# A change to a kernel

A Trainium2 kernel in Tile. Each change is traced through the code before it is run; then its result is given, and at the end why.

## The inputs

From the reference program:

~~~python
D_MODEL = 1024
BATCH = 1
SEQ = 256
DEPTH = 1
MEM_TOKENS = 256
EPS = 1e-6
MLA_HEADS = 8
MLA_NOPE = 64
MLA_ROPE = 32
MLA_V = 64
MLA_Q_RANK = 256
MLA_KV_RANK = 128
ROPE_BASE = 10000.0
Q_BLOCK = 128
HY_WIDTH = D_MODEL - MLA_HEADS * MLA_V
HY_ORDER = 2
HY_DIRS = 2
HY_BANDS = 16
HY_EMB = 1 + 2 * HY_BANDS
HY_FFN = 64
HY_TARGET = 1e-2
HY_FAST_PCT = 0.3
HY_SLOW_PCT = 1.5
OFF_Q = 0
OFF_KV = OFF_Q + MLA_Q_RANK
OFF_KR = OFF_KV + MLA_KV_RANK
OFF_HY = OFF_KR + MLA_ROPE
IN_COLS = OFF_HY + 3 * HY_WIDTH
MEM_HEADS = 4
MEM_HEAD_DIM = D_MODEL // MEM_HEADS
N_GROUPS = 4
EXPERTS_PER_GROUP = 8
TOP_K_IN_GROUP = 2
D_EXPERT = 256
D_MIX = D_MODEL
D_LRU = D_MIX // 2
D_ATTN = D_MIX - D_LRU
N_LRU_BLOCKS = 8
LRU_BLOCK = D_LRU // N_LRU_BLOCKS
CONV_WIDTH = 4
LRU_C = 8.0
N_HEADS = 8
HEAD_DIM = D_ATTN // N_HEADS
MOBA_BLOCK = 256
MOBA_TOPK = 3
Q_CHUNK = 32
REL_BUCKETS = 32
REL_MAX_DIST = 128
N_EXPERTS = N_GROUPS * EXPERTS_PER_GROUP
EXPERT_TOPK = 2
MOE_ROWS = 128
N_MOD = 6
def setup_inputs(seed=0):
    out = dict(first_inputs(seed))
    for name, value in second_inputs(seed + 1).items():
        if name != "x":
            out[name + "_2"] = value
    return out
def setup_inputs(seed=0):
    import zlib
    import numpy as np
    out = dict(_drawn_inputs(seed))
    spreads = {}
    factors = {'q_norm_g': 2.975,
     'hy_freq': 5.737,
     'attn_out_g': 3.166,
     'hy_out_g': 2.954,
     'cross_norm_g': 8.0,
     'mem_norm_g': 5.685,
     'ffn_norm_g': 3.702,
     'b_route_group': 7.656,
     'b_route_expert': 4.25,
     'final_norm_g': 20.798,
     'b_ada_2': 3.617,
     'conv_b_2': 8.0,
     'w_gate_a_2': 3.259,
     'b_gate_a_2': 64.0,
     'b_gate_x_2': 23.312,
     'rel_bias_2': 2.814,
     'norm_lru_g_2': 94.589,
     'norm_attn_g_2': 79.118,
     'ln1_b_2': 2.69,
     'b_router_group_2': 38.42,
     'b_router_expert_2': 60.756,
     'ln2_b_2': 2.76}
    for name, (base, spread) in spreads.items():
        noise = np.random.default_rng([zlib.crc32(name.encode()), seed]).standard_normal(out[name].shape)
        drawn = base * np.exp(spread * noise) if base else spread * noise
        out[name] = __import__('jax').numpy.asarray(drawn.astype(out[name].dtype))
    for name, factor in factors.items():
        out[name] = (out[name] * factor).astype(out[name].dtype)
    return out
~~~

## The kernel

This version passes the check below. Parts that the changes do not touch are left out, as marked.

~~~python
import math
from contextlib import ExitStack
import numpy as np
import concourse.bass as bass
import concourse.tile as tile
from concourse import mybir
F32 = mybir.dt.float32
F32R = mybir.dt.float32r
BF16 = mybir.dt.bfloat16
I32 = mybir.dt.int32
AF = mybir.ActivationFunctionType
ALU = mybir.AluOpType
AX = mybir.AxisListType
PSUM = bass.MemoryType.PSUM
P = 128
S = 256
D = 1024
# ... lines 18 to 27 stand in the diff
def _pc_layout():
    off = 0
# ... lines 30 to 60 left out
    for j in (0, 1, 3, 4):
        add(f"mod{j}", 8)
    for j in (3, 4):
        add(f"mod{j}p", 8)
    return off
NPC = _pc_layout()
CS = {"ident": (0, 128), "ones": (128, 128), "tri": (256, 128), "iota": (384, 128), "iota8": (512, 8), "onec": (520, 8),
      "iota1": (528, 128), "trii": (656, 32), "anti": (688, 128)}
NCS = 816
def _col(v):
    return np.ascontiguousarray(np.asarray(v).reshape(-1, P).T)
def _consts():
    f32 = np.float32
    cs = np.zeros((P, NCS), f32)
    cs[:, 0:128] = np.eye(P)
    cs[:, 128:256] = 1.0
# ... lines 77 to 79 left out
    half = 16
# ... lines 81 to 89 left out
    cs[:, 512:520] = np.arange(8)[None] - 8.0
    cs[:, 520:528] = 1.0
    cs[:, 528:656] = np.arange(1, P + 1)[None]
    cs[:32, 656:688] = np.triu(np.ones((32, 32)))
    cs[:, 688:816] = np.eye(P)[::-1]
    t = np.arange(S, dtype=np.float64)
    th = 2 * np.pi * np.mod(np.outer(t, 2 * np.arange(P) + 1), 1024) / 1024
    ff = np.concatenate([np.cos(th), -np.sin(th)], 1)
    ffp = np.ascontiguousarray(ff.reshape(P, 2, 2, P)).astype(f32)
# ... lines 99 to 106 left out
    negt = np.ascontiguousarray((-t01).reshape(P, 2))
# ... lines 108 to 112 left out
    oh = np.zeros((33, 384), f32)
# ... lines 114 to 124 left out
    cs, rope, ffp, ggp, zt, negt, oh = _consts()
# ... lines 126 to 206 left out
    w2 = g["w_in_2"][0]
# ... lines 208 to 222 left out
class Kern:
    def __init__(self, tc, d, ctx):
        self.tc, self.nc, self.d = tc, tc.nc, d
        self.cst = ctx.enter_context(tc.tile_pool(name="cst", bufs=1))
        self.sm = ctx.enter_context(tc.tile_pool(name="sm", bufs=2))
        self.psp = ctx.enter_context(tc.tile_pool(name="psp", bufs=1, space=PSUM))
        self.rings, self.turn, self.nsplit = [], 0, 0
    def open_ring(self, ctx, name, bufs, side="left"):
# ... lines 231 to 237 stand in the diff
        return self.psp.tile([P, 512], F32, tag="pq", name=name, bufs=3)
    def big(self, i, name, dt=F32):
# ... lines 240 to 254 stand in the diff
    def p(self, name, i=0, n=1):
        o, _ = PC[name]
        return self.pc[:, o + i : o + i + n]
    def mm(self, out, lhsT, rhs, start, stop):
        return self.nc.tensor.matmul(out, lhsT, rhs, start=start, stop=stop)
# ... lines 260 to 266 left out
        return self.nc.tensor.transpose(out, in_, self.c("ident")[:n, :n])
    def rsqrt(self, src, mul, add, n, name):
        V = self.nc.vector
        v = self.sm.tile([P, n], F32, tag=f"rv{n}", name=name + "v")
        V.tensor_scalar(v, src, float(mul), float(add), ALU.mult, ALU.add)
        ih = self.sm.tile([P, n], I32, tag=f"ri{n}", name=name + "i")
        V.tensor_scalar(ih, v.bitcast(I32), 1, None, ALU.logical_shift_right)
        yi = self.sm.tile([P, n], I32, tag=f"ry{n}", name=name + "y", bufs=6)
# ... lines 275 to 283 stand in the diff
        for t in range(TT):
# ... lines 285 to 295 stand in the diff
            self.mm(out[:, t : t + 1], sq[:, t * P : (t + 1) * P], self.c("onec")[:, 0:1], True, True)
    def split(self, wt, half, pool):
        src = wt[:, half * 1024 : (half + 1) * 1024]
        hi, lo = (pool.tile([P, 1024], F32R, tag="w" + n, name="w" + n, bufs=3) for n in ("hi", "lo"))
        self.nc.scalar.copy(hi, src)
        self.nsplit += 1
        eng = self.nc.gpsimd if self.nsplit % 3 == 0 else self.nc.vector
        eng.tensor_tensor(lo, src, hi.bitcast(F32), ALU.subtract)
        return hi, lo
    def split_act(self, ps, hi, lo, scale, bias=None):
        A, V = self.nc.scalar, self.nc.vector
        if bias is None:
            A.activation(hi, ps, AF.Copy, scale=scale)
            V.scalar_tensor_tensor(lo, ps, scale, hi.bitcast(F32), ALU.mult, ALU.subtract)
# ... lines 310 to 314 left out
    def gemm_t(self, wt, src, pool, between=None):
        ph = self.ps()
        for half in range(2):
            if half and between is not None:
                between()
            hi, lo = (z.rearrange("p (k c) -> p k c", k=4) for z in self.split(wt, half, pool))
# ... lines 321 to 326 left out
    def gemm_tok(self, srcT, wsrc, ks, pool, k0=0, between=None, apart=0):
        pm = [[(self.pq if 2 * t + n < apart else self.ps)(f"pm{t}{n}") for n in range(2)] for t in range(TT)]
        for c, sw in enumerate(wsrc):
            if c == 1 and between is not None:
                between()
            wt = self.w(sw)
            for kk in range(2):
                hi, lo = self.split(wt, kk, pool)
                k = 2 * c + kk
                for t in range(TT):
                    toks = slice(t * P, (t + 1) * P)
                    for n in range(2):
                        cols = slice(n * 512, (n + 1) * 512)
                        self.mm3(pm[t][n], (srcT[0][:, k0 + k, toks], srcT[1][:, k0 + k, toks]), (hi[:, cols], lo[:, cols]), k == 0, k == ks - 1)
        return pm
    def softmax_rows(self, ps, out, scale=None):
# ... lines 343 to 345 left out
        nc.vector.tensor_reduce(nm, pv, AX.X, ALU.max, negate=True)
        if scale is not None:
            nc.vector.tensor_tensor(nm, nm, scale, ALU.mult)
        sm = self.sm.tile([P, TT], F32, tag="smx", name="smx", bufs=4)
        for t in range(TT):
# ... lines 351 to 358 stand in the diff
            for qt in range(TT):
                self.tr(ps[:, kt * S + qt * P : kt * S + (qt + 1) * P], p[:, qt, kt * P : (kt + 1) * P])
        self.nc.scalar.copy(pt.rearrange("p a b -> p (a b)"), ps)
    def halves(self, b):
        return b.rearrange("p (k t) -> p k t", k=KD)
    def phase_a(self, c1, c2, after_first_part):
        nc, d, tc = self.nc, self.d, self.tc
        V, A, G = nc.vector, nc.scalar, nc.gpsimd
        pl = c1.enter_context(tc.tile_pool(name="pa1", bufs=1))
        pr = c2.enter_context(tc.tile_pool(name="pa", bufs=1, side="right"))
        def L(shape, name, dt=F32, tag=None, bufs=1):
            return pl.tile(shape, dt, tag=tag or name, name=name, bufs=bufs)
        def R(shape, name, dt=F32, tag=None, bufs=1):
            return pr.tile(shape, dt, tag=tag or name, name=name, bufs=bufs)
        def big(i, name, dt=F32):
            return pr.tile([P, 2048], dt, tag=f"q{i}", name=name)
# ... lines 375 to 385 left out
        dec, hw3 = big(0, "dec"), big(2, "hw3")[:65, :]
        nc.sync.dma_start(hw3, d["hw3"])
        nc.sync.dma_start(dec, d["decay"].to_broadcast([P, 2048]))
        ff, gg = L([P, 2, 2, P], "ff"), L([P, 2, 2, P], "gg")
        rope = L([P, 3 * S], "rope")
# ... lines 391 to 397 stand in the diff
        def sines(ps_in, b, f, out):
# ... lines 399 to 412 left out
        ph = self.ps()
# ... lines 414 to 420 left out
        sqx = self.halves(big(3, "sqx"))
        A.activation(sqx, xt, AF.Square)
        ut = L([P, 12, S], "ut")
        def hyena_in(c, base, ph=None):
# ... lines 425 to 437 left out
        phs = [self.gemm_t(win[0], xs, pr)]
        ph = self.ps()
# ... lines 440 to 447 stand in the diff
        phs.append(self.gemm_t(win[1], xs, pr))
        rxb = L([P, S], "rxb")
        pb = self.ps()
        self.bcast(pb, rx)
# ... lines 452 to 461 left out
        ph = phs[2]
        for k in range(2):
            A.activation(qg[:, k, :], ph[:, k * S : (k + 1) * S], AF.Copy, scale=self.p("qg", k))
        A.activation(sq.rearrange("p a b -> p (a b)"), ph, AF.Square)
        V.tensor_tensor(sq[:, 0, :], sq[:, 0, :], sq[:, 1, :], ALU.add)
# ... lines 467 to 475 stand in the diff
                V.tensor_tensor(ex[:, q * 512 : (q + 1) * 512], ph, ex[:, q * 512 : (q + 1) * 512], ALU.mult)
            e4 = ex.rearrange("p (o r c) -> p o r c", o=2, r=2)
# ... lines 478 to 482 left out
        ph = self.gemm_t(win[3], xs, pr)
# ... lines 484 to 486 left out
        for n in range(2):
            for ri, src in ((0, ke), (1, ko)):
# ... lines 489 to 491 left out
                od = L([P, HY], "od")
# ... lines 493 to 495 left out
        pcol = self.ps("pcol")
# ... lines 497 to 520 left out
        mixh, mixl = xh, xl
        accs = {}
# ... lines 523 to 577 left out
        pb = self.ps()
# ... lines 579 to 608 left out
        mraw, sqm = mm_[:, 0], mm_[:, 1]
        nc.sync.dma_start(mraw, d["memt"].rearrange("p k t -> p (k t)"))
        memt = self.halves(mraw)
# ... lines 612 to 618 left out
        def flip(e):
# ... lines 620 to 622 left out
        def values(h, pts):
# ... lines 624 to 627 left out
            squares(po[:, :S], "a", h == 0)
# ... lines 629 to 640 stand in the diff
            if h + 2 < 8:
                es.append(scores(h + 2))
            pts.append(flip(es[h]))
            if h % 2:
                values(h - 1, pts[h - 1 :])
# ... lines 646 to 664 stand in the diff
                    V.scalar_tensor_tensor(xs_, pm[t][n], r[:, t : t + 1], xs_, ALU.mult, ALU.add)
        mk = self.halves(big(2, "mk"))
        def mem_keys(c):
# ... lines 668 to 682 stand in the diff
        mv = big(0, "mv").rearrange("p (t d) -> p t d", t=TT)
        pm = self.gemm_tok((mh, ml), [d["wmv"][c] for c in range(4)], KD, pr)
# ... lines 685 to 712 left out
        pm = None
# ... lines 714 to 720 left out
        pm = self.gemm_tok((oh_, ol_), [d["wmo"][c] for c in range(4)], KD, pr)
# ... lines 722 to 725 left out
    def transposed(self, src, dst, affine, plain=None):
        A = self.nc.scalar
# ... lines 728 to 744 left out
    def conditioning(self):
        nc, d = self.nc, self.d
        G = nc.gpsimd
        sc = self.cst.tile([P, KD], F32, name="sc")
# ... lines 749 to 754 left out
        for j in MODS:
            pm = self.ps("pada")
            for k in range(KD):
                if k % 2 == 0:
                    wt = self.ada_tiles.pop(0)
                for q in range(4):
                    rows = slice(32 * q, 32 * q + 32)
# ... lines 762 to 764 left out
                    self.mm(pm[rows, :256], cz[:, k, :], wt[:, c0 : c0 + 256], j not in GATES and k == 0, k == KD - 1)
                if k in (1, 3, 5):
                    yield
            part = self.scratch("part")
# ... lines 769 to 782 stand in the diff
    def filler(self, n):
        for _ in range(n):
            self.ada_load(1)
            self.ada_run(1)
    def mod(self, j):
        return self.modd[j : j + 1, :]
    def mod_cols(self, t, j, natural):
        src = self.mod(j)
# ... lines 791 to 799 left out
        ohb = pool.tile([33, 384], F32, tag="od", name="ohb")
# ... lines 801 to 803 left out
        ph = self.ps()
# ... lines 805 to 809 left out
    def before_b(self, pool):
        nc, d = self.nc, self.d
# ... lines 812 to 822 stand in the diff
        V.tensor_scalar(self.sc1, self.sc1, 1.0, None, ALU.add)
        base = self.bdd[0:8, 0:384]
        flip = self.big(1, "flip").rearrange("p (b h k) -> p b h k", b=2, h=8)
# ... lines 826 to 837 stand in the diff
        V.tensor_tensor(s_, ab, lam, ALU.min)
        A.activation(s_, s_, AF.Exp)
# ... lines 840 to 844 left out
        for j in range(15, 0, -2):
            V.tensor_tensor(pl, pl, s2, ALU.mult)
            V.tensor_scalar(pl, pl, 1.0 / j, None, ALU.add)
        V.tensor_tensor(pl, pl, s_, ALU.mult)
        V.tensor_scalar(ab, ab, 0.0, None, ALU.max)
# ... lines 850 to 855 stand in the diff
        for t in range(TT):
            st = self.sm.tile([P, 2, 6], F32, tag="bst", name="bst", bufs=2)
            for i in range(2):
                V.bn_stats(st[:, i, :], src[:, t, i * 512 : (i + 1) * 512])
# ... lines 860 to 862 left out
        V = self.nc.vector
# ... lines 864 to 869 left out
    def phase_b(self, poolx, pool):
        nc, d = self.nc, self.d
        V, A, G = nc.vector, nc.scalar, nc.gpsimd
        x, n = self.x, self.tokens(self.big(2, "nb"))
        bt, sn8 = self.bt, self.sn8
        def T(shape, name, dt=F32, tag=None, bufs=1):
# ... lines 876 to 890 stand in the diff
        ms, va = v[:, 0:TT], v[:, TT:]
        V.tensor_tensor(ms, sb[:, :, 0], sb[:, :, 1], ALU.add)
        V.tensor_scalar(ms, ms, 1.0 / D, EPS, ALU.mult, ALU.add)
        mv = self.sm.tile([P, TT, 2], F32, tag="mv", name="mvb", bufs=2)
# ... lines 895 to 897 left out
        rf = self.rsqrt(v, 1.0, 0.0, 2 * TT, "rb")
        r, f = rf[:, 0:TT], rf[:, TT:]
        ra = self.sm.tile([P, TT], F32, name="ra")
        V.tensor_scalar(ra, r, ALPHA, None, ALU.mult)
# ... lines 902 to 909 stand in the diff
        qk = X([P, 2, 4, S], "qk")
# ... lines 911 to 915 left out
        accs = {}
# ... lines 917 to 924 left out
        def scores(h):
            i, j = divmod(h, 2)
            rows = slice(64 * j, 64 * j + 64)
# ... lines 928 to 982 left out
        xc = T([P, 4, S], "xc")
# ... lines 984 to 998 left out
        gate_in(0)
# ... lines 1000 to 1007 stand in the diff
        av, th = T([P, 4, S], "av"), T([P, 4, S], "th")
        V.tensor_tensor(rg, rg, sn8.rearrange("p (i o) -> p i o", o=1).broadcast_to([P, 4, S]), ALU.mult)
        A.activation(th, rg, AF.Tanh, scale=-1.0)
        A.activation(av, rg, AF.Exp)
# ... lines 1012 to 1028 left out
        def project(half, key, between=None, apart=0):
            pm = self.gemm_tok((mgh, mgl), [d["wout2"][2 * half + c] for c in range(2)], 4, pool, 4 * half, between, apart)
            pcol = self.ps("bcol")
            self.colsum(pcol[:, 0:2], accs[key])
            r = self.rsqrt(pcol[:, 0:2], 1.0 / 512, LN_EPS, 2, "r" + key)
            for t in range(TT):
                for q in range(2):
                    cols = slice(q * 512, (q + 1) * 512)
                    y = T([P, 512], "thy", bufs=2)
                    V.scalar_tensor_tensor(y, pm[t][q], r[:, t : t + 1], g1[:, cols], ALU.mult, ALU.mult)
                    G.tensor_tensor(x[:, t, cols], x[:, t, cols], y, ALU.add)
# ... lines 1040 to 1046 stand in the diff
        self.norm_affine(x, ln1g, ln1b)
        mv = self.stats(x, "mvn")
        r = self.rsqrt(mv[:, :, 1], 1.0, LN_EPS, TT, "ln2")
        self.n = self.tokens(self.big(2, "nm"))
        for t in range(TT):
            V.tensor_scalar(self.n[:, t, :], x[:, t, :], mv[:, t, 0:1], r[:, t : t + 1], ALU.subtract, ALU.mult)
    def last(self, out):
        nc, x = self.nc, self.x
        V = nc.vector
        for i in range(2):
            for t in range(TT):
                cols = slice(i * 512, (i + 1) * 512)
                (nc.gpsimd if t else V).tensor_tensor(self.acc[:, t, cols], self.acc[:, t, cols], self.g2[:, cols], ALU.mult)
                V.scalar_tensor_tensor(x[:, t, cols], x[:, t, cols], ALPHA, self.acc[:, t, cols], ALU.mult, ALU.add)
        self.norm_affine(x, self.ln2g, self.ln2b)
# ... lines 1062 to 1068 stand in the diff
        with ExitStack() as ctx:
            pool = ctx.enter_context(self.tc.tile_pool(name="moe", bufs=1, side="right", reuse_waits="tile"))
            def T(shape, name, dt=F32, tag=None, bufs=1):
                return pool.tile(shape, dt, tag=tag or name, name=name, bufs=bufs)
# ... lines 1073 to 1081 stand in the diff
                for j in range(2):
                    for t in range(TT):
                        k = 2 * kk + j
                        self.tr(ph[:, j * S + t * P : j * S + (t + 1) * P], n[:, t, k * P : (k + 1) * P])
                dst = nt[:, 2 * kk : 2 * kk + 2, :].rearrange("p j t -> p (j t)")
                if kk % 2:
# ... lines 1088 to 1097 stand in the diff
            hi = T([P, TT, KD, P], "hi", F32R)
            lo = T([P, TT, KD, P], "lo", F32R)
            def s4(name, *shape):
                return T([P, TT, *shape], name)
            def first(diff, io, name):
# ... lines 1103 to 1107 left out
                oh = s4(name + "o", sh[2])
# ... lines 1109 to 1147 left out
            pr = self.ps("prank")
            tri, ones = self.c("tri"), self.c("ones")
            self.mm(pr[:, 0:32], tri, me[:, 0], True, True)
            self.mm(pr[:, 32:64], ones, me[:, 0], True, False)
# ... lines 1152 to 1162 stand in the diff
            V.tensor_reduce(pg, gex, AX.X, ALU.add)
# ... lines 1164 to 1169 left out
            V.tensor_tensor(wc[:, :, 1:2], wc[:, :, 0:1], ex, ALU.mult)
            w8, w8b = s4("w8", 8), s4("w8b", 8)
            V.tensor_tensor(w8, o1, bc(wc[:, :, 0:1], [P, TT, 8]), ALU.mult)
# ... lines 1173 to 1179 stand in the diff
            def gather(oh, xe, width):
                per = 512 // width
                for kk in range(0, KD, per):
                    pg_ = self.ps("pga")
                    for j in range(per):
                        k = kk + j
                        i = 0
                        for t in range(TT):
                            for part in (hi, lo):
                                self.mm(pg_[:, j * width : (j + 1) * width], part[:, t, k, :], oh[:, t, :], i == 0, i == 3)
                                i += 1
                    for k in range(kk, kk + per):
                        g, pk = gp[:, k : k + 1], pg_[:, (k - kk) * width : (k - kk + 1) * width]
                        if k % 2 and bp is None:
                            A.activation(xe[:, k, :], pk, AF.Copy, scale=g)
                        elif k % 2:
                            A.activation(xe[:, k, :], pk, AF.Identity, scale=g, bias=bp[:, k : k + 1])
                        elif bp is None:
                            V.tensor_scalar(xe[:, k, :], pk, g, None, ALU.mult)
                        else:
                            V.tensor_scalar(xe[:, k, :], pk, g, bp[:, k : k + 1], ALU.mult, ALU.add)
# ... lines 1201 to 1209 left out
            def hidden(xe, gu, ws, rows, tag=""):
                pgu = self.ps("pgu")
                for part, ws_ in enumerate(gu):
                    for k in range(KD):
                        for e, wt in enumerate(ws_):
                            self.mm(pgu[64 * e : 64 * e + 64, part * 256 : part * 256 + 256], xe[:, k, 64 * e : 64 * e + 64],
                                    wt[:, k * 256 : (k + 1) * 256], k == 0, k == KD - 1)
                sl = T([P, 256], "sl")
                A.activation(sl[:rows], pgu[:rows, 0:256], AF.Silu)
                hw = T([P, 2, P], "hw" + tag, bufs=1 if tag else 2)
                V.scalar_tensor_tensor(hw[:rows], pgu[:rows, 256:512].rearrange("p (q j) -> p j q", j=2), ws[:rows],
                                       sl[:rows].rearrange("p (q j) -> p j q", j=2), ALU.mult, ALU.mult)
                return hw
# ... lines 1223 to 1231 left out
                    py = self.ps("py")
# ... lines 1233 to 1253 left out
            def prepare(quad):
                oh = T([P, TT, S], "oh", F32R, bufs=2)
                ohw = T([P, TT, S], "ohw", bufs=2)
                for t in range(TT):
                    e4 = rank[:, t, 4 * quad : 4 * quad + 4].rearrange("p (e o) -> p e o", o=1)
# ... lines 1259 to 1268 stand in the diff
                oh = T([P, TT, 64], "oh", F32R, bufs=2)
                ohw = T([P, TT, 64], "ohv")
                for t in range(TT):
                    hit = [T([P, 64], f"hit{c}") for c in range(2)]
                    for c in range(2):
                        V.tensor_scalar(hit[c], iota1[:, 0:64], ovs[:, v, t, c : c + 1], wc[:, t, c : c + 1], ALU.is_equal, ALU.mult)
                    V.tensor_tensor(ohw[:, t], hit[0], hit[1], ALU.add)
# ... lines 1276 to 1286 stand in the diff
            V.tensor_scalar(nov, cnt, 64.0, None, ALU.is_gt)
# ... lines 1288 to 1314 left out
            for v in range(8):
                V.tensor_scalar(ovs[:, v], ov, 64.0 * v, None, ALU.subtract)
            n_ov = nc.values_load(ovi[0:1, 8:9], min_val=0, max_val=31, skip_runtime_bounds_check_because="clamped")
# ... lines 1318 to 1333 stand in the diff
                        cur = overflow(v, None)
                        scatter(*todo)
                        todo = cur
            used = [list(r["used"]) for r in self.rings]
# ... lines 1338 to 1346 left out
def build(tc, d, out, stop=None):
    nc = tc.nc
    with ExitStack() as ctx:
        K = Kern(tc, d, ctx)
        T = lambda shape, name: K.cst.tile(shape, F32, name=name)
        K.cs, K.pc = T([P, NCS], "cs"), T([P, NPC], "pc")
        K.x = T([P, TT, D], "x")
        nc.sync.dma_start(K.pc, d["pc"])
        def pool(c, name, side="left"):
            return c.enter_context(tc.tile_pool(name=name, bufs=1, side=side, reuse_waits="tile"))
        def done(name):
            if stop == name:
                nc.sync.dma_start(out.rearrange("(t p) d -> p t d", p=P), K.x)
            return stop == name
        K.open_ring(ctx, "ring1", 4)
# ... lines 1362 to 1369 stand in the diff
            nc.vector.tensor_tensor(w, w, g.rearrange("p (k o) -> p k o", o=1).broadcast_to([P, KD, 36]), ALU.mult)
        def router_weights():
            for i, sfx in enumerate(("", "2")):
                nc.gpsimd.dma_start(br[i], d["br" + sfx].to_broadcast([P, 36]))
                nc.gpsimd.dma_start(wr[i], d["wr" + sfx])
            gained(wr[0], K.p("ffng", 0, 8))
        K.router_weights = router_weights
        ctx2 = ctx.enter_context(ExitStack())
        with ExitStack() as c2:
# ... lines 1379 to 1391 stand in the diff
                K.mod_cols(t, j, natural)
            sh2, sc2, sh2p, sc2p = K.mods
            for t in (sc2, sc2p):
# ... lines 1395 to 1398 left out
            row = K.sm.tile([1, 36], F32, name="srow")
            nc.vector.tensor_copy(row, ph[0:1, 0:36])
            K.mm(ph[:, 64:100], K.c("ones")[0:1, :], row, True, True)
# ... lines 1402 to 1425 stand in the diff
    from concourse.bass_utils import run_bass_kernel_spmd
# ... lines 1427 to 1434 left out
~~~

## The check

Each version is built for the chip and then run in the instruction-level simulator with its race detector on. The run must end, and the outputs must be finite and agree with the reference within bounds. A version can fail by a data race, a semaphore race, a deadlock, NaN or inf, wrong values, a read of memory that it has not written, or a refusal by the build. The simulator fills memory that was never written with NaN and refuses most reads of bytes that still belong to an earlier tile. Tile gives a tile its slot at its first write; tiles of one tag take their slots in the order in which the code first writes them, while other ready work may be reordered; a deadlock over slots is found when the kernel is built.

## Change 1, to the kernel above

~~~diff
--- before.py
+++ after.py
@@ -18,10 +18,11 @@
 TT = S // P
 KD = D // P
 EPS = 1e-6
-MODS = (0, 1, 3, 2, 4, 5)
+MODS = (0, 1, 5, 3, 2, 4)
 GATES = (2, 5)
 LN_EPS = 1e-5
 HY = 512
+LATE = 7
 NE = 32
 ALPHA = 2.0 ** 0.25
 PC = {}
@@ -231,7 +232,7 @@
         pool = ctx.enter_context(self.tc.tile_pool(name=name, bufs=bufs, side=side, reuse_waits="tile"))
         ring = {"pool": pool, "used": [-1] * bufs, "next": 0, "name": name}
         self.rings.append(ring)
-        ctx.callback(self.rings.remove, ring)
+        ctx.callback(lambda: self.rings.remove(ring))
     def ps(self, name="ps"):
         return self.psp.tile([P, 512], F32, tag="ps", name=name, bufs=5)
     def pq(self, name):
@@ -240,15 +241,17 @@
         return self.cst.tile([P, 2048], dt, tag=f"b{i}", name=name)
     def tokens(self, b):
         return b.rearrange("p (t d) -> p t d", t=TT)
-    def w(self, src, name="w", among=None, but=()):
-        ring = min((r for r in self.rings if r["name"] in (among or r["name"]) and r["name"] not in but), key=lambda r: r["used"][r["next"]])
-        ring["used"][ring["next"]] = self.turn
-        ring["next"] = (ring["next"] + 1) % len(ring["used"])
-        self.turn += 1
-        t = ring["pool"].tile([P, 2048], F32, tag="w", name=name)
+    def w(self, src, name="w", among=None, but=(), late=0):
+        t = self.slot(name, among, but, late)
         n = src.shape[1]
         self.nc.sync.dma_start(t[:, :n], src)
         return t
+    def slot(self, name, among=None, but=(), late=0):
+        ring = min((r for r in self.rings if r["name"] in (among or r["name"]) and r["name"] not in but), key=lambda r: r["used"][r["next"]])
+        ring["used"][ring["next"]] = self.turn + late
+        ring["next"] = (ring["next"] + 1) % len(ring["used"])
+        self.turn += 1
+        return ring["pool"].tile([P, 2048], F32, tag="w", name=name)
     def c(self, name):
         o, n = CS[name]
         return self.cs[:, o : o + n]
@@ -275,9 +278,15 @@
         V.tensor_scalar(yi, ih, -1.0, 1597463007.0, ALU.mult, ALU.add)
         y = yi.bitcast(F32)
         a = self.sm.tile([P, n], F32, tag=f"ra{n}", name=name + "a")
+        if n <= 2:
+            V.tensor_scalar(v, v, -0.5, None, ALU.mult)
         for _ in range(3):
-            V.tensor_tensor(a, y, y, ALU.mult)
-            V.scalar_tensor_tensor(a, a, -0.5, v, ALU.mult, ALU.mult)
+            if n <= 2:
+                for i in range(n):
+                    V.scalar_tensor_tensor(a[:, i : i + 1], y[:, i : i + 1], v[:, i : i + 1], y[:, i : i + 1], ALU.mult, ALU.mult)
+            else:
+                V.tensor_tensor(a, y, y, ALU.mult)
+                V.scalar_tensor_tensor(a, a, -0.5, v, ALU.mult, ALU.mult)
             V.scalar_tensor_tensor(y, a, 1.5, y, ALU.add, ALU.mult)
         return y
     def bcast(self, ps_out, col):
@@ -285,11 +294,11 @@
             dg = self.sm.tile([P, P], F32, tag="diag", name="dg", bufs=2)
             self.nc.vector.tensor_scalar(dg, self.c("ident"), col[:, t : t + 1], None, ALU.mult)
             self.mm(ps_out[:, t * P : (t + 1) * P], self.c("ones"), dg, True, True)
-    def sumsq(self, src, name):
+    def sumsq(self, src, name, junk):
         o = self.sm.tile([P, TT], F32, tag="ssq", name=name, bufs=4)
-        for t in range(TT):
-            j = self.sm.tile([P, D], BF16, tag="junk", name="junk", bufs=1)
-            self.nc.scalar.activation(j, src[:, t, :], AF.Square, accum_out=o[:, t : t + 1])
+        junk = self.tokens(junk)
+        for t in range(TT):
+            self.nc.scalar.activation(junk[:, t, :], src[:, t, :], AF.Square, accum_out=o[:, t : t + 1])
         return o
     def colsum(self, out, sq):
         for t in range(TT):
@@ -351,8 +360,7 @@
             nc.scalar.activation(out[:, t, :], pv[:, t, :], AF.Exp, bias=nm[:, t : t + 1],
                                  scale=1.0 if scale is None else scale[:, t : t + 1], accum_out=sm[:, t : t + 1])
         nc.vector.reciprocal(sm, sm)
-        for t in range(TT):
-            nc.vector.tensor_scalar(out[:, t, :], out[:, t, :], sm[:, t : t + 1], None, ALU.mult)
+        nc.gpsimd.tensor_tensor(out, out, sm.rearrange("p (t o) -> p t o", o=1).broadcast_to([P, TT, S]), ALU.mult)
     def probs_t(self, p, pt):
         ps = self.pq("pst")
         for kt in range(TT):
@@ -391,7 +399,7 @@
         nc.sync.dma_start(ff, d["ff"])
         win.append(self.w(d["win"][3]))
         nc.sync.dma_start(rope, d["rope"])
-        self.scratch = lambda name: L([P, 512], name, tag="od")
+        self.scratch = lambda name: L([P, 256], name, tag="od")
         self.ada, self.ada_tiles, self.ada_next = self.conditioning(), [], 0
         filler = self.filler
         self.ada_run(1)
@@ -440,8 +448,9 @@
         self.mm(ph[:64, :S], hw2, h1, True, True)
         G.memset(h2[64:65, :], 1.0)
         sines(ph[:64, :S], "hb2", "hf1", h2[:64, :])
-        sxk = L([P, S], "sxk", tag="sqt", bufs=2)
-        V.tensor_reduce(sxk, sqx.rearrange("p k t -> p t k"), AX.X, ALU.add)
+        for k in (4, 2, 1):
+            G.tensor_tensor(sqx[:, 0:k, :], sqx[:, 0:k, :], sqx[:, k : 2 * k, :], ALU.add)
+        sxk = sqx[:, 0, :]
         ps = self.ps()
         self.colsum(ps[:, 0:TT], sxk)
         rx = self.rsqrt(ps[:, 0:TT], 1.0 / D, EPS, TT, "rx")
@@ -467,9 +476,10 @@
         A.activation(dec, dec, AF.Abs)
         ke = big(3, "ke").rearrange("p (t o c) -> p t o c", t=2, o=2)
         ko = big(4, "ko").rearrange("p (t o c) -> p t o c", t=2, o=2)
+        exs = [big(1, "ex"), dec]
         for t in range(2):
-            ex = big(1, "ex")
-            A.activation(ex, dec, AF.Exp, scale=self.p("negt", t))
+            A.activation(exs[t], dec, AF.Exp, scale=self.p("negt", t))
+        for t, ex in enumerate(exs):
             for q in range(4):
                 ph = self.ps()
                 self.mm(ph, h2.rearrange("p (i two) -> p two i", two=2)[:, t, :], hw3[:, q * 512 : (q + 1) * 512], True, True)
@@ -629,12 +639,12 @@
             self.split_act(po[:, :S], mixh[:, h // 2, :], mixl[:, h // 2, :], self.p("attng", h // 2))
         def memory():
             A.activation(sqm, mraw, AF.Square)
-            V.tensor_reduce(sms, sqm.rearrange("p (k t) -> p t k", k=KD), AX.X, ALU.add)
             for k in range(KD):
-                g = self.p("memg", k)
-                A.activation(mh[:, k, :], memt[:, k, :], AF.Copy, scale=g)
-                V.scalar_tensor_tensor(ml[:, k, :], memt[:, k, :], g, mh[:, k, :].bitcast(F32), ALU.mult, ALU.subtract)
-        sms = R([P, S], "sms", tag="smb")
+                A.activation(memt[:, k, :], memt[:, k, :], AF.Copy, scale=self.p("memg", k))
+            for half in range(2):
+                ks = slice(4 * half, 4 * half + 4)
+                A.copy(mh[:, ks, :], memt[:, ks, :])
+                G.tensor_tensor(ml[:, ks, :], memt[:, ks, :], mh[:, ks, :].bitcast(F32), ALU.subtract)
         mh, ml = self.halves(big(3, "mh", F32R)), self.halves(big(4, "ml", F32R))
         es, pts = [scores(0), scores(1)], []
         for h in range(8):
@@ -646,19 +656,24 @@
         inverse(1, y1)
         memory()
         filler(4)
-        pcol = self.ps("pcolm")
-        self.colsum(pcol[:, 0:2], sms)
-        rm = self.rsqrt(pcol[:, 0:2], 1.0 / D, EPS, TT, "rm")
-        pb = self.ps()
-        self.bcast(pb, rm)
         rmb = R([P, S], "rmb", tag="smb")
-        A.copy(rmb, pb[:, :S])
-        pcol = self.ps("pcol2")
-        self.colsum(pcol[:, 0:2], accs["h"])
-        self.colsum(pcol[:, 2:4], accs["a"])
-        rha = self.rsqrt(pcol[:, 0:4], 1.0 / HY, EPS, 4, "rha")
-        def project(half, r):
-            pm = self.gemm_tok((mixh, mixl), [d["wout"][2 * half + c] for c in range(2)], 4, pr, 4 * half)
+        rs = []
+        def roots():
+            pcol = self.pq("pcolm")
+            for t in range(TT):
+                for k in range(KD):
+                    self.mm(pcol[:, t : t + 1], sqm[:, k * S + t * P : k * S + (t + 1) * P], self.c("onec")[:, 0:1], k == 0, k == KD - 1)
+            rs.append(self.rsqrt(pcol[:, 0:2], 1.0 / D, EPS, TT, "rm"))
+            pcol = self.pq("pcol2")
+            self.colsum(pcol[:, 0:2], accs["h"])
+            self.colsum(pcol[:, 2:4], accs["a"])
+            rs.append(self.rsqrt(pcol[:, 0:4], 1.0 / HY, EPS, 4, "rha"))
+            pb = self.pq("pb")
+            self.bcast(pb, rs[0])
+            A.copy(rmb, pb[:, :S])
+        def project(half, between=None):
+            pm = self.gemm_tok((mixh, mixl), [d["wout"][2 * half + c] for c in range(2)], 4, pr, 4 * half, between)
+            r = rs[1][:, 2 * (1 - half) : 2 * (1 - half) + 2]
             for t in range(TT):
                 for n in range(2):
                     xs_ = self.x[:, t, n * 512 : (n + 1) * 512]
@@ -668,15 +683,16 @@
             ph = self.gemm_t(self.w(d["wmk"][c]), (mh, ml), pr)
             V.tensor_tensor(mk[:, 2 * c : 2 * c + 2, :], ph.rearrange("p (j t) -> p j t", j=2),
                             rmb.rearrange("p (j t) -> p j t", j=1).broadcast_to([P, 2, S]), ALU.mult)
-        project(1, rha[:, 0:2])
+        project(1, roots)
+        rm = rs[0]
         mem_keys(0)
         mem_keys(1)
-        project(0, rha[:, 2:4])
+        project(0)
         c1.close()
         after_first_part()
         mem_keys(2)
         mem_keys(3)
-        rc = self.rsqrt(self.sumsq(self.x, "sx1"), 1.0 / D, EPS, TT, "rc")
+        rc = self.rsqrt(self.sumsq(self.x, "sx1", big(1, "junk")), 1.0 / D, EPS, TT, "rc")
         rc16 = self.sm.tile([P, TT], F32, name="rc16")
         V.tensor_scalar(rc16, rc, 1.0 / 16.0, None, ALU.mult)
         self.transposed(self.x, lambda k: (xh[:, k, :], xl[:, k, :]), lambda k: (self.p("crossg", k), None))
@@ -769,14 +785,14 @@
             nc.scalar.copy(part[:, :256], pm[:, :256])
             nc.gpsimd.dma_start(self.modd[j : j + 1].rearrange("o (q n) -> (o q) n", q=4), part.rearrange("(q r) n -> q r n", r=32)[:, 0, :256])
             yield
-    def ada_load(self, n):
+    def ada_load(self, n, among=None):
         for _ in range(n):
             j, c = divmod(self.ada_next, 4)
             self.ada_next += 1
             if c == 0 and MODS[j] in GATES:
                 self.bada = self.scratch("bada")
                 self.nc.gpsimd.dma_start(self.bada[:4, :256], self.d["bada"][MODS[j]])
-            self.ada_tiles.append(self.w(self.d["wada"][MODS[j], c]))
+            self.ada_tiles.append(self.w(self.d["wada"][MODS[j], c], among=among))
     def ada_run(self, n):
         for _ in range(n):
             next(self.ada)
@@ -812,11 +828,6 @@
         V, A = nc.vector, nc.scalar
         def T(shape, name):
             return pool.tile(shape, F32, name=name)
-        self.bda, self.bdx = T([P, 4, P], "bda"), T([P, 4, P], "bdx")
-        nc.sync.dma_start(self.bda, d["bda"])
-        nc.sync.dma_start(self.bdx, d["bdx"])
-        self.fg = T([P, D], "fg")
-        nc.sync.dma_start(self.fg, d["fg"].to_broadcast([P, D]))
         self.sh1, self.sc1 = T([P, KD], "sh1"), T([P, KD], "sc1")
         self.mod_cols(self.sh1, 0, False)
         self.mod_cols(self.sc1, 1, False)
@@ -826,12 +837,6 @@
         for b, off in ((0, 0), (1, P)):
             nc.gpsimd.dma_start(flip[:, b], bass.AP(base.tensor, base.offset + off, [[1, P], [384, 8], [1, P]]))
         yield
-        self.bt = T([P, 8, 2, P], "bt")
-        for b in range(2):
-            for half in range(2):
-                ph = self.ps()
-                self.mm(ph, self.c("anti"), flip[:, b, 4 * half : 4 * half + 4, :].rearrange("p h k -> p (h k)"), True, True)
-                A.copy(self.bt[:, 4 * half : 4 * half + 4, b, :], ph.rearrange("p (h k) -> p h k", h=4))
         lam = self.p("lam2", 0, 4)
         ab, s_, s2, pl = (T([P, 4], f"sp{i}") for i in range(4))
         V.tensor_scalar(ab, lam, -1.0, None, ALU.mult)
@@ -850,6 +855,21 @@
         V.scalar_tensor_tensor(pl, pl, 2.0, ab, ALU.mult, ALU.add)
         self.sn8 = T([P, 4], "sn8")
         V.tensor_scalar(self.sn8, pl, -8.0, None, ALU.mult)
+        yield
+        self.bt = self.slot("bt", ("ring7",)).rearrange("p (h b k) -> p h b k", h=8, b=2)
+        for b in range(2):
+            for half in range(2):
+                ph = self.ps()
+                self.mm(ph, self.c("anti"), flip[:, b, 4 * half : 4 * half + 4, :].rearrange("p h k -> p (h k)"), True, True)
+                A.copy(self.bt[:, 4 * half : 4 * half + 4, b, :], ph.rearrange("p (h k) -> p h k", h=4))
+        yield
+        self.away = [r for r in self.rings if r["name"] == "ring7"]
+        self.rings.remove(self.away[0])
+        rings = ("ring1", "ring2")
+        self.ada_load(2, rings)
+        self.fg = self.w(d["fg"].to_broadcast([P, D]), "fg", rings)[:, :D]
+        self.ada_load(2, rings)
+        self.ada_run(1)
     def stats(self, src, name):
         V = self.nc.vector
         mv = self.sm.tile([P, TT, 2], F32, tag="mv", name=name, bufs=2)
@@ -876,15 +896,17 @@
             return pool.tile(shape, dt, tag=tag or name, name=name, bufs=bufs)
         def X(shape, name, dt=F32, tag=None, bufs=1):
             return poolx.tile(shape, dt, tag=tag or name, name=name, bufs=bufs)
-        self.scratch = lambda name: T([P, 512], name, tag="thy", bufs=2)
-        self.ada_load(4)
+        self.scratch = lambda name: T([P, 256], name, tag="thy", bufs=2)
+        bda, bdx = X([P, 4, P], "bda"), X([P, 4, P], "bdx")
+        nc.sync.dma_start(bda, d["bda"])
+        nc.sync.dma_start(bdx, d["bdx"])
         sb = self.sm.tile([P, TT, 2], F32, name="sb")
         st = self.sm.tile([P, TT, 2, 6], F32, name="stb")
         for i in range(2):
             for t in range(TT):
                 cols = slice(i * 512, (i + 1) * 512)
                 (G if t else V).tensor_tensor(n[:, t, cols], x[:, t, cols], self.fg[:, cols], ALU.mult)
-                j = self.sm.tile([P, 512], BF16, tag="junk", name="junk", bufs=1)
+                j = X([P, 512], "junk", BF16)
                 A.activation(j, x[:, t, cols], AF.Square, accum_out=sb[:, t, i : i + 1])
                 V.bn_stats(st[:, t, i, :], n[:, t, cols])
         v = self.sm.tile([P, 2 * TT], F32, name="vb")
@@ -902,8 +924,8 @@
         for t in range(TT):
             A.activation(x[:, t, :], n[:, t, :], AF.Copy, scale=ra[:, t : t + 1])
             V.tensor_scalar(n[:, t, :], n[:, t, :], mv[:, t, 0:1], f[:, t : t + 1], ALU.subtract, ALU.mult)
+        self.ada_run(3)
         uh, ul = self.halves(self.big(1, "uh", F32R)), T([P, KD, S], "ul", F32R)
-        self.ada_run(4)
         self.transposed(n, lambda k: (uh[:, k, :], ul[:, k, :]), lambda k: (self.sc1[:, k : k + 1], self.sh1[:, k : k + 1]))
         def gemm_t(c, between=None):
             return self.gemm_t(self.w(d["win2"][c]), (uh, ul), pool, between)
@@ -1000,8 +1022,8 @@
         rg, ig = T([P, 4, S], "rg"), T([P, 4, S], "ig")
         for i in range(4):
             ph = self.ps()
-            self.mm(ph[:, :S], self.bda[:, i, :], xc[:, i, :], True, True)
-            self.mm(ph[:, S:], self.bdx[:, i, :], xc[:, i, :], True, True)
+            self.mm(ph[:, :S], bda[:, i, :], xc[:, i, :], True, True)
+            self.mm(ph[:, S:], bdx[:, i, :], xc[:, i, :], True, True)
             A.activation(rg[:, i, :], ph[:, :S], AF.Sigmoid, bias=self.p("ba2", i))
             A.activation(ig[:, i, :], ph[:, S:], AF.Sigmoid, bias=self.p("bx2", i))
         step()
@@ -1040,7 +1062,6 @@
         project(1, "a", step)
         self.router2()
         project(0, "l", None, 3)
-        self.filler(4)
         ln1g, ln1b = T([P, D], "ln1g", tag="ig"), T([P, D], "ln1b", tag="av")
         nc.sync.dma_start(ln1g, d["ln1g"].to_broadcast([P, D]))
         nc.sync.dma_start(ln1b, d["ln1b"].to_broadcast([P, D]))
@@ -1062,7 +1083,19 @@
         o = out.rearrange("(t p) d -> p t d", p=P)
         for t in range(TT):
             nc.sync.dma_start(o[:, t], x[:, t])
-    def moe(self, n, r, acc, wr, br, weights, gp, bp, spare, apart, during):
+    def logits(self, nt, wr, lt):
+        pl = self.ps("plog")
+        parts = [slice(64 * c, 64 * c + 36) for c in range(2)]
+        for k in range(KD):
+            self.mm(pl[parts[k % 2], :S], wr[:, k, :], nt[:, k, :], k < 2, k >= KD - 2)
+        self.nc.scalar.copy(lt[parts[0]], pl[parts[0], :S])
+        self.nc.vector.tensor_copy(lt[parts[1]], pl[parts[1], :S])
+        pl = self.ps("plogt")
+        for t in range(TT):
+            for c, q in enumerate(parts):
+                self.mm(pl[:, t * 36 : (t + 1) * 36], lt[q, t * P : (t + 1) * P], self.c("ident")[q, q], c == 0, c == 1)
+        return pl
+    def moe(self, n, r, acc, wr, br, weights, gp, bp, spare, apart, held, during):
         nc, d = self.nc, self.d
         V, A, G = nc.vector, nc.scalar, nc.gpsimd
         fresh = acc is None
@@ -1073,9 +1106,12 @@
             def bc(ap, shape):
                 return ap.broadcast_to(shape)
             def load(pair):
-                return [[self.w(d[m][2 * pair + e], but=apart if pair == NE // 2 - 1 else ()) for e in range(2)] for m in weights]
-            ahead = [load(0), load(1)]
+                among, but = (held, apart) if pair == NE // 2 - 1 else (None, ())
+                return [[self.w(d[m][2 * pair + e], among=None if i == 2 else among, but=but, late=LATE * (i == 2)) for e in range(2)] for i, m in enumerate(weights)]
+            self.scratch = lambda name: T([P, 256], name, tag={"bada": "hwv", "part": "sl"}[name])
             work = during()
+            next(work)
+            ahead = [load(0), load(1), load(2)]
             nt = self.halves(self.big(1, "nt"))
             for kk in range(4):
                 ph = self.ps()
@@ -1088,10 +1124,8 @@
                     V.tensor_copy(dst, ph)
                 else:
                     A.copy(dst, ph)
-            pl = self.ps("plog")
-            for t in range(TT):
-                for k in range(KD):
-                    self.mm(pl[:, t * 36 : (t + 1) * 36], nt[:, k, t * P : (t + 1) * P], wr[:, k, :], k == 0, k == KD - 1)
+            pl = self.logits(nt, wr, T([P, S], "lt", tag="sl"))
+            next(work, None)
             lg = T([P, TT, 36], "lg")
             for t in range(TT):
                 V.scalar_tensor_tensor(lg[:, t, :], pl[:, t * 36 : (t + 1) * 36], 1.0 if r is None else r[:, t : t + 1], br, ALU.mult, ALU.add)
@@ -1152,11 +1186,13 @@
             self.mm(pr[:, 32:64], tri, me[:, 1], False, True)
             for t in range(TT):
                 self.mm(pr[:32, 64:65], me[:, t], self.c("onec")[:, 0:1], t == 0, t == 1)
+            ns = n if r is None else self.tokens(self.big(2, "ns"))
             for t in range(TT):
-                nv = n[:, t, :].rearrange("p (q k) -> p k q", k=KD)
-                sc = 1.0 if r is None else r[:, t : t + 1]
-                A.activation(hi[:, t], nv, AF.Copy, scale=sc)
-                V.scalar_tensor_tensor(lo[:, t], nv, sc, hi[:, t].bitcast(F32), ALU.mult, ALU.subtract)
+                if r is not None:
+                    A.activation(ns[:, t, :], n[:, t, :], AF.Copy, scale=r[:, t : t + 1])
+                nv = ns[:, t, :].rearrange("p (q k) -> p k q", k=KD)
+                A.copy(hi[:, t], nv)
+                G.tensor_tensor(lo[:, t], nv, hi[:, t].bitcast(F32), ALU.subtract)
             rank = T([P, TT, NE], "rank")
             V.scalar_tensor_tensor(rank, pr[:, 0:64].rearrange("p (t e) -> p t e", t=TT), 1.0, me, ALU.add, ALU.mult)
             pg = s4("pg", 1)
@@ -1173,7 +1209,7 @@
             V.tensor_tensor(w8b, o2, bc(wc[:, :, 1:2], [P, TT, 8]), ALU.mult)
             V.tensor_tensor(w8, w8, w8b, ALU.add)
             we = spread(w8, "we")
-            xodd = self.halves(self.big(2, "xo"))
+            xe = self.halves(self.big(2, "xe"))
             if fresh:
                 acc = self.acc = self.tokens(self.big(1, "acc"))
             iota1 = self.c("iota1")
@@ -1259,10 +1295,8 @@
                     w4 = we[:, t, 4 * quad : 4 * quad + 4].rearrange("p (e o) -> p e o", o=1)
                     V.tensor_tensor(oh[:, t].rearrange("p (e s) -> p e s", e=4), i4, bc(e4, [P, 4, 64]), ALU.is_equal)
                     G.tensor_tensor(ohw[:, t].rearrange("p (e s) -> p e s", e=4), oh[:, t].bitcast(F32).rearrange("p (e s) -> p e s", e=4), bc(w4, [P, 4, 64]), ALU.mult)
-                xe = T([P, KD, S], "xe") if quad % 2 == 0 else xodd
-                gather(oh, xe, S)
-                return xe, ohw
-            def static_pair(xe, ohw, wts, j):
+                return oh, ohw
+            def static_pair(ohw, wts, j):
                 s, ws = back(ohw[:, :, j * P : (j + 1) * P], P)
                 return hidden(xe[:, :, j * P : (j + 1) * P], wts[:2], ws, P), wts[2], s, P
             def overflow(v, among, tag=""):
@@ -1276,11 +1310,12 @@
                     V.tensor_scalar(oh[:, t], ohw[:, t], 0.0, None, ALU.is_gt)
                 ev = nc.sync.value_load(ovi[0:1, v : v + 1], min_val=0, max_val=31)
                 wts = [[self.w(d[m][bass.ds(ev, 1)].rearrange("o p n -> (o p) n"), among=among)] for m in weights]
-                xe = T([P, KD, 64], "xe")
-                gather(oh, xe, 64)
+                xo = T([P, KD, 64], "xo")
+                gather(oh, xo, 64)
                 s, ws = back(ohw, 64, tag)
-                return hidden(xe, wts[:2], ws, 64, tag), wts[2], s, 64
-            nxt = prepare(0)
+                return hidden(xo, wts[:2], ws, 64, tag), wts[2], s, 64
+            oh, ohw = prepare(0)
+            gather(oh, xe, S)
             nov = T([32, 1], "nov")
             cnt = T([32, 1], "cnt")
             V.tensor_copy(cnt, pr[:32, 64:65])
@@ -1318,16 +1353,18 @@
             todo = None
             for pair in range(NE // 2):
                 quad, j = divmod(pair, 2)
-                if j == 0:
-                    xe, ohw = nxt
                 wts = ahead.pop(0) if ahead else load(pair)
-                cur = static_pair(xe, ohw, wts, j)
-                if j == 0 and quad + 1 < NE // 4:
-                    nxt = prepare(quad + 1)
+                cur = static_pair(ohw, wts, j)
+                if quad + 1 < NE // 4:
+                    if j == 0:
+                        nxt = prepare(quad + 1)
+                    else:
+                        oh, ohw = nxt
+                        gather(oh, xe, S)
                 if todo is not None:
                     scatter(*todo)
                 todo = cur
-                if pair in (2, 5):
+                if pair in (2, 5, 14, 15):
                     next(work, None)
                 if pair == 9:
                     for v in range(spare):
@@ -1362,8 +1399,9 @@
         cb, cm = ctx.enter_context(ExitStack()), ctx.enter_context(ExitStack())
         def after_first_part():
             K.open_ring(ctx2, "ring2", 3)
+            K.open_ring(ctx2, "ring7", 1)
             K.pers = pool(cb, "pers")
-            K.open_ring(cm, "ring3", 2)
+            K.open_ring(cm, "ring3", 3)
         br = [T([P, 36], f"br{i}") for i in range(2)]
         wr = [T([P, KD, 36], f"wr{i}") for i in range(2)]
         def gained(w, g):
@@ -1379,13 +1417,14 @@
             K.phase_a(c2.enter_context(ExitStack()), c2, after_first_part)
         if done("A"):
             return
-        K.open_ring(cm, "ring4", 3, "right")
-        r = K.rsqrt(K.sumsq(K.x, "sf"), 1.0 / D, EPS, TT, "rf")
+        K.open_ring(cm, "ring4", 4, "right")
+        r = K.rsqrt(K.sumsq(K.x, "sf", K.big(2, "junk")), 1.0 / D, EPS, TT, "rf")
         def during():
-            before = K.before_b(K.pers)
-            next(before)
+            K.ada_load(4)
             yield
-            next(before, None)
+            K.ada_run(4)
+            yield
+            yield from K.before_b(K.pers)
         K.mods = [K.cst.tile([P, KD], F32, name=n) for n in ("sh2", "sc2", "sh2p", "sc2p")]
         def router2():
             for t, (j, natural) in zip(K.mods, ((3, False), (4, False), (3, True), (4, True))):
@@ -1402,24 +1441,27 @@
             nc.vector.tensor_tensor(br[1], ph[:, 64:100], br[1], ALU.add)
             gained(wr[1], sc2)
         K.router2 = router2
-        K.moe(K.x, r, K.x, wr[0], br[0], ("wg", "wu", "wd"), K.p("ffngp", 0, 8), None, 0, ("ring1",), during)
+        K.moe(K.x, r, K.x, wr[0], br[0], ("wg", "wu", "wd"), K.p("ffngp", 0, 8), None, 0, ("ring3",), ("ring4",), during)
         if done("M1"):
             return
         cm.close()
         with ExitStack() as c4:
             K.phase_b(pool(c4, "pbx"), pool(c4, "pb", "right"))
+        K.rings += K.away
         cb.close()
         if done("B"):
             return
-        mid = pool(ctx, "mid")
         sc2p, sh2p = K.mods[3], K.mods[2]
-        K.open_ring(ctx, "ring5", 5)
-        K.g2, K.ln2g, K.ln2b = (mid.tile([P, D], F32, name=n) for n in ("g2", "ln2g", "ln2b"))
+        K.open_ring(ctx, "ring5", 4)
+        K.open_ring(ctx, "ring6", 3)
         def rows():
-            for t, src in ((K.g2, K.mod(5)), (K.ln2g, d["ln2g"]), (K.ln2b, d["ln2b"])):
-                nc.sync.dma_start(t, src.to_broadcast([P, D]))
             yield
-        K.moe(K.n, None, None, wr[1], br[1], ("w1", "w3", "w2"), sc2p, sh2p, 1, ("ring5",), rows)
+            yield
+            yield
+            yield
+            yield
+            K.g2, K.ln2g, K.ln2b = (K.w(src.to_broadcast([P, D]), "row", but=("ring6",))[:, :D] for src in (K.mod(5), d["ln2g"], d["ln2b"]))
+        K.moe(K.n, None, None, wr[1], br[1], ("w1", "w3", "w2"), sc2p, sh2p, 1, ("ring6",), ("ring5",), rows)
         K.last(out)
 def kernel(**inputs):
     import concourse.bacc as bacc
~~~

### Trace

1. Hunks in order.
- MODS becomes (0,1,5,3,2,4), and LATE=7 is added.
- The ring callback becomes a lambda. `w` splits into `w` and `slot`, and `late` is added to `used`.
- `rsqrt` gets a form for n<=2. `sumsq` takes a junk buffer. The softmax scaling moves to GpSimd.
- Phase A: scratch narrows to 256, sqx is folded in place, `exs` reuses `dec`, `memory` scales memt in place, and `roots` runs inside `project(1)` on `pq` banks.
- `ada_load` takes `among`. `before_b` loses bda/bdx/fg tiles, puts bt in ring7 and takes ring7 away.
- Phase B loads bda/bdx itself, moves the ada runs and drops `filler(4)`.
- New `logits` writes PSUM tiles "plog" and "plogt" and SBUF `lt` (tag "sl").
- MoE: `held`, three pairs ahead, `ns`, and one `xe` in b2. Build: ring3 holds 3, ring4 4, ring7 1, ring5 4, ring6 3.

2. Does conditioning still deliver each row in time? Each mod takes four tiles and four yields. The removed phase B code ran 4 early and 4 near the end; phase A covers 8 tiles, now mods 0 and 1. `during` loads 4 and runs 4 (mod 5). `before_b` loads 2+2 and runs 1, and phase B runs 3 (mod 3); the eight `step` calls of phase B load and run the last 8 (mods 2 and 4). The total is 24. Mods 0 and 1 precede `mod_cols`, mod 2 precedes g1, 3 and 4 precede `router2`, and 5 precedes `K.mod(5)`. The matmul lines using bada are left out.

3. `rsqrt`: v becomes -0.5v after `ih` has read it. The step gives a = y·v·y = -0.5v·y², then y(a+1.5). It equals the old formula, and the [P,1] scalar `v[:, i:i+1]` is a legal pointer operand.

4. sqx fold: k=4 adds planes 4..7 onto 0..3, k=2 adds 2,3 onto 0,1, and k=1 adds 1 onto 0. `sxk = sqx[:, 0, :]` is the full sum. GpSimd touches SBUF only. `exs`: the t=0 activation reads dec before the t=1 activation overwrites it in place, and the tracked WAR orders them.

5. `memory`: sqm is squared from mraw before the in-place scaling of memt, which views the same bytes. mh and ml split the scaled value, as before. `roots` uses three pq banks while `project` holds four ps banks. In "pcolm" t=0 finishes k=0..7 before t=1 starts, so its bits being cleared does no harm. `rs[1][:, 2*(1-half):...]` gives 0:2 for half 1 and 2:4 for half 0, as the removed calls did. The holder of q1 before "junk" is left out.

6. Can the rings deadlock? The first MoE has 4+3+1+3+4=15 slots. It asks for 4 ada tiles and 18 ahead, so the last seven wait. They wait for `ada_run(4)` or pair 0, neither of which needs them. By parameter order `apart=("ring3",)` and `held=("ring4",)`. Pair 15's four wg/wu tiles fit ring4's four slots. A hand run of the LRU, assuming 14 tiles after `after_first_part`, leaves wd(13), wg(14) and wu(14) tiles in ring4 before load(15). They are released by scatter(13) and hidden(14), before hidden(15) is due. wd(14) lies in ring3.

7. Does bt in ring7 block? In the same run, ring7's last tile before bt is a wg tile of pair 14, released by its `hidden`. wd(15) finds ring2's head (83) older than ring7's (94), so it does not queue behind bt. `self.rings.remove` then hides ring7 until `K.rings += K.away`. The five tiles at pair 15 go 1,1,1,1,2, and `ada_run(1)` needs only the first. It closes without a cycle.

8. Generator count: the six `next` calls give load, run, flip, sn8, bt, and the tail at pair 15. flip occupies b1 from pair 2 to 14. Nothing else takes b1 there, since `acc` is K.x.

9. b2: ns is read into hi/lo, then xe is first written by `gather(oh, xe, S)`. Regathering at j=1 follows `static_pair`'s reads in code order. In the second MoE n is finished at the same point. "lt" and "part" share "sl", and part comes after lt's readers.

10. `logits`, first half: `self.mm(pl[parts[k % 2], :S], wr[:, k, :], nt[:, k, :], k < 2, k >= KD - 2)`. Even k goes to partitions 0:36 (quadrants 0,1), odd k to 64:100 (quadrants 2,3). Starts at k=0 and k=1 clear different quadrants, so neither clears the other. K is 128 in both, so these are column tiles, which may share a bank on disjoint partitions. The copies cover both 36-row ranges, and no unwritten row is read later.

11. `logits`, second half: `self.mm(pl[:, t * 36 : (t + 1) * 36], lt[q, t * P : (t + 1) * P], self.c("ident")[q, q], c == 0, c == 1)`. At t=0, c=0 the operands sit on partitions 0:36, so the row tile starts at 0 with 64 rows. At t=0, c=1 they sit on 64:100, so the row tile starts at 64. Both have M=128 and write the same 36 columns on all four quadrants of one bank. At t=1 the pair repeats on columns 36:72 of that bank. The arithmetic is right: ident[64:100,64:100] is an identity, and start at c=0 then accumulation sums even and odd halves.

12. What orders c=0 against c=1? Both are TensorE, with only queue order. The Trainium skill's PSUM page states that different row tiles may not access one bank at the same time, that software must synchronise them, and that two such writes into one bank × quadrant raise a collision, with wrong sums possible. The tensor engine page says matmuls in distinct row groups run concurrently, with starts about 4 ns apart. In-order completion does not keep overlapping streams out of the same bank. Is there a wait? The four matmuls are adjacent with no instruction between them. All share the single "plogt" tile, and Tile gives a same-engine PE pair queue order only. The suspicion stands.

13. Did the removed code have this? It ran all of K=128 (`nt[:, k, ...]`, `wr[:, k, :]`), a single full row tile, so the hazard is new. It is reached in the first MoE, and again in the second.

14. Remaining: phase B's `bda`/`bdx` are loaded into poolx before use. fg is a ring1 tile read at phase B's start. `K.w(..., "row")` at pair 15 takes g2, ln2g and ln2b outside ring6, after six `next` calls matching the five yields. The pool space totals cannot be formed from the printed lines.

15. Weighing: values, counts and rings close as far as printed. The one open fault is the pair of row tiles accumulating into one bank with nothing but queue order between them. It does not depend on an unseen line, only on the checker treating row tiles as concurrent. The forecast is a PSUM bank conflict in `logits`, in the first MoE.

Verdict before the run: it fails with a data race (chance of passing: 35 in 100).

### Result

The version deadlocked.

~~~text
DeadlockException: Deadlock detected!
Tile w_7133 (needed by I-7134, InstDMACopy from kernel.py::247) is waiting for a slot of tag 'w' (without tag= or offset=, a tile's tag is its name) of pool 'ring7' (bufs=1); all of that tag's slots are held by bt_4624.
Tile pga_4782 (needed by I-4751, BassTileConditionalBlock from kernel.py::1375) is waiting for a slot of tag 'ps' of pool 'psp' (bufs=5); only 1 of that tag's slots is held (by pada_4742), but this control-flow block can't start until as many are free as its body uses.
Tile w_6053 (needed by I-6054, InstDMACopy from kernel.py::247) is waiting for a slot of tag 'w' (without tag= or offset=, a tile's tag is its name) of pool 'ring1' (bufs=4); all of that tag's slots are held by fg_4736, w_5873, w_5933, w_5993.
Tile w_6167 (needed by I-6168, InstDMACopy from kernel.py::247) is waiting for a slot of tag 'w' (without tag= or offset=, a tile's tag is its name) of pool 'ring2' (bufs=3); all of that tag's slots are held by w_4645, w_4647, w_6133.
If the tiles on a line above must be live at the same time, raise bufs= for their tag or give some of them another tag.
  line 1473, in kernel: with tile.TileContext(nc, schedule_with_timeline_sim=True) as tc:
~~~

## Trying a fix

The second line of the message is the root: the block at line 1375 starts with `pga_4782` and waits for tag `ps` (5 slots) while `pada_4742` holds one. The fifth `yield` segment of `before_b`, run at pair 15, ends with the added `self.ada_run(1)`. It makes `pada` for mod 3 and stops at k=1. The other three steps stand in `phase_b`, behind the block, and their `part` lies in phase B's pool, whose space likely waits for the MoE pool. So block and `pada` wait for each other. `bt_4624` and `fg_4736` are read only in phase B; the ring7, ring1 and ring2 lines follow. A repair must keep `pada` from spanning the block: all four steps move into `phase_b`. The loads stay early.

~~~diff
--- before.py
+++ after.py
@@ -870,5 +870,4 @@
         self.fg = self.w(d["fg"].to_broadcast([P, D]), "fg", rings)[:, :D]
         self.ada_load(2, rings)
-        self.ada_run(1)
     def stats(self, src, name):
         V = self.nc.vector
@@ -925,5 +924,5 @@
             A.activation(x[:, t, :], n[:, t, :], AF.Copy, scale=ra[:, t : t + 1])
             V.tensor_scalar(n[:, t, :], n[:, t, :], mv[:, t, 0:1], f[:, t : t + 1], ALU.subtract, ALU.mult)
-        self.ada_run(3)
+        self.ada_run(4)
         uh, ul = self.halves(self.big(1, "uh", F32R)), T([P, KD, S], "ul", F32R)
         self.transposed(n, lambda k: (uh[:, k, :], ul[:, k, :]), lambda k: (self.sc1[:, k : k + 1], self.sh1[:, k : k + 1]))
~~~

No `ps` tile is then live across the block, and mod 3 still gets its four steps before `router2`. Four ada tiles and `fg` now stay held together: with the two ring2 tiles of the message that makes seven, just the 4+3 slots of ring1 and ring2. The block's own weights likely come from ring3. The open risks are a left-out use of those rings and the two row tiles in `logits`, which the deadlock kept from being checked. Chance of passing: 66 in 100.

The patched version failed with a data race.

~~~text
PsumBankConflict: PSUM bank conflict (core 0): PE WRITE(plogt_2651) and the earlier PE WRITE(plogt_2651) both use PSUM bank 2, partitions 0-31, and nothing orders them: the earlier instruction is PE instruction #1404 and engine PE is only synchronized with PE instructions through #1403. PSUM collision: two Tensor Engine matmuls from different row tiles (stationary operands at SBUF partitions 0 and 64, tiling mode 64x128) write the same PSUM bank quadrant (partitions 0-127 and 0-127) without ordering. The PE array runs different row tiles of one tiling mode concurrently; on trn2 this is NRT error 1004 (PSUM_COLLISION) at 4 or more fp32 columns per matmul and silently wrong sums at 1-2 columns. Order the two with a semaphore wait, or put them on different banks. (neuron-cc's scheduler fences such pairs, in a pass concourse does not run; Tile serializes the accesses to each PSUM bank.)
[cut]
~~~

### A second try, on top of the first

The first fault is gone: the build completes, and the race of trace steps 11 and 12, which the deadlock hid, now shows. Both writes are to `plogt_2651`, bank 2. Instruction #1404 is the earlier write; PE has synchronized with itself only through #1403. The added loop in `logits` issues, for each t, c=0 from `lt` rows 0:36 and c=1 from rows 64:100: row tiles at 0 and 64, mode 64x128, both writing 128 partitions of one bank. Queue order is no wait. A repair can give each row tile a bank: one `plogt` tile per c, each matmul a group of its own, and the halves added by VectorE where `lg` is formed. That keeps the even/odd column tiles of the first half. The slip would recur in the second MoE through the same method. The message ends in [cut].

~~~diff
--- before.py
+++ after.py
@@ -1090,8 +1090,8 @@
         self.nc.scalar.copy(lt[parts[0]], pl[parts[0], :S])
         self.nc.vector.tensor_copy(lt[parts[1]], pl[parts[1], :S])
-        pl = self.ps("plogt")
+        pl = [self.ps(f"plogt{c}") for c in range(2)]
         for t in range(TT):
             for c, q in enumerate(parts):
-                self.mm(pl[:, t * 36 : (t + 1) * 36], lt[q, t * P : (t + 1) * P], self.c("ident")[q, q], c == 0, c == 1)
+                self.mm(pl[c][:, t * 36 : (t + 1) * 36], lt[q, t * P : (t + 1) * P], self.c("ident")[q, q], True, True)
         return pl
     def moe(self, n, r, acc, wr, br, weights, gp, bp, spare, apart, held, during):
@@ -1128,5 +1128,6 @@
             lg = T([P, TT, 36], "lg")
             for t in range(TT):
-                V.scalar_tensor_tensor(lg[:, t, :], pl[:, t * 36 : (t + 1) * 36], 1.0 if r is None else r[:, t : t + 1], br, ALU.mult, ALU.add)
+                for c in range(2):
+                    V.scalar_tensor_tensor(lg[:, t, :], pl[c][:, t * 36 : (t + 1) * 36], 1.0 if r is None else r[:, t : t + 1], lg[:, t, :] if c else br, ALU.mult, ALU.add)
             hi = T([P, TT, KD, P], "hi", F32R)
             lo = T([P, TT, KD, P], "lo", F32R)
~~~

Each bank now receives matmuls of one row tile only, and two live tiles never share a bank. The sum becomes `r*pl[0] + br + r*pl[1]`, equal up to rounding, with one PSUM input per VectorE instruction. Two of five `ps` slots are held for a short stretch that closes before `pada` is needed. What remains is a later fault that this stop hid, since nothing after the first `logits` has run in the simulator, or a route near a tie. Chance of passing: 80 in 100.

The patched version passed the check.

The run confirms that no `pada` spans the block and that the two banks end the collision; the patched version was not run on a chip. Both faults are cured. Two details of the tries are wrong. The added `self.ada_run(1)` ends the fourth segment of `before_b`, which is the sixth of `during`, not a fifth. The `plogt` tiles are also not done before every `pada`: in the first MoE the `next(work, None)` after `logits` runs `K.ada_run(4)`, which makes mod 5's `pada` in code order before `lg` reads them. The three tiles still fit in the five `ps` slots. Given up are the early first step of mod 3 and the summing in PSUM, which VectorE now does. That `part` waits for the MoE pool's space, and that the block's weights come from ring3, rested on left-out lines; no run tested them.

## Why change 1 failed

Two rules decide the case. Tile schedules a runtime conditional as one unit, so every slot that its body uses must be obtainable before the block starts. The message itself says so. A tile whose last use is held up behind the block therefore must not keep one of those slots. Before the change phase B both loaded the tiles of its mods and ran all their steps, so no accumulation was left half done at the block.

The second rule is the Trainium skill's, on its PSUM page: different row tiles may not write one bank at the same time, and software must keep them apart. Tile gives two adjacent TensorE accesses to one bank of one tile queue order only. Before the change each router matmul contracted all 128 partitions as one full-height tile, so there was no second row tile to meet.

On a chip. The build stops while the instructions are being ordered, so no program exists and nothing reaches a chip.

The trace in hindsight. Step 7 went wrong in "It closes without a cycle." It counted the SBUF tile that the step needs and not the PSUM tile that the step leaves open. Step 2 had even recorded the split, one run in `before_b` and three in phase B, without asking what lives between them. The printed `yield` at k=1, `bufs=5` on tag "ps" and Tile's rule for conditionals were the place to look. Step 15's claims that counts and rings close and that the row tiles are the one open fault fall with it.

Steps 10 to 13 hold. The row-tile fault that they named was real: the first run stopped in the build before it could show, and the second run reported it in the first `logits`. The verdict's data race was thus a true fault of the changed version, but not the failure reported first.

To carry over. For each tag that a runtime conditional block uses, count the slots that its body needs against those that can be free before it starts. A tile whose last use is held up behind the block leaves one slot fewer; that deadlocks only when too few remain. A generator that yields inside a PSUM accumulation group easily leaves such a tile. A deadlock found in the build clears no race suspected in the same code: mend that too, with one bank for each row tile or a semaphore wait between the two writes.
